# A change to a kernel

A Trainium2 kernel in raw Bass for eight cores. Each change is traced through the code before it is run; then its result is given, and at the end why.

## The inputs

From the reference program:

~~~python
D_MODEL = 1024
BATCH = 8
SEQ = 2048
DEPTH = 1
N_ATTN_HEADS = 8
HEAD_DIM = 64
D_ATTN = N_ATTN_HEADS * HEAD_DIM
D_POOL = D_MODEL - D_ATTN
POOL_WINDOWS = (2, 4, 8, 16)
N_POOL_GROUPS = len(POOL_WINDOWS)
POOL_GROUP_DIM = D_POOL // N_POOL_GROUPS
D_MIX = D_ATTN + D_POOL
D_IN_PROJ = 3 * D_ATTN + D_POOL
MOBA_BLOCK = 256
MOBA_TOPK = 3
Q_CHUNK = 128
ROPE_THETA = 10000.0
D_FF = ((8 * D_MODEL // 3 + 127) // 128) * 128
CONV_WIDTH = 3
RMS_EPS = 1e-6
NEG_INF = -1e30
kernel_name = "hybrid_moba_pool_convffn_layer"
def setup_inputs(seed: int = 0) -> dict:
    key = jax.random.key(seed)
    ks = jax.random.split(key, 16)
    f32 = jnp.float32
    def nrm(k, shape, scale):
        return jax.random.normal(k, shape, f32) * scale
    return {
        "x": nrm(ks[0], (BATCH, SEQ, D_MODEL), 1.0),
        "norm_mix_pre": 1.0 + nrm(ks[1], (DEPTH, D_MODEL), 0.05),
        "w_in": nrm(ks[2], (DEPTH, D_MODEL, D_IN_PROJ), D_MODEL ** -0.5),
        "w_pool": nrm(ks[3], (DEPTH, N_POOL_GROUPS, POOL_GROUP_DIM, POOL_GROUP_DIM), POOL_GROUP_DIM ** -0.5),
        "b_pool": nrm(ks[4], (DEPTH, D_POOL), 0.01),
        "pool_scale": 1.0 + nrm(ks[5], (DEPTH, D_POOL), 0.1),
        "w_out": nrm(ks[6], (DEPTH, D_MIX, D_MODEL), D_MIX ** -0.5),
        "norm_mix_post": 1.0 + nrm(ks[7], (DEPTH, D_MODEL), 0.05),
        "norm_ffn_pre": 1.0 + nrm(ks[8], (DEPTH, D_MODEL), 0.05),
        "w_up": nrm(ks[9], (DEPTH, D_MODEL, 2 * D_FF), D_MODEL ** -0.5),
        "conv_w": nrm(ks[10], (DEPTH, CONV_WIDTH, 1, 2 * D_FF), CONV_WIDTH ** -0.5),
        "conv_b": nrm(ks[11], (DEPTH, 2 * D_FF), 0.01),
        "w_down": nrm(ks[12], (DEPTH, D_FF, D_MODEL), D_FF ** -0.5),
        "norm_ffn_post": 1.0 + nrm(ks[13], (DEPTH, D_MODEL), 0.05),
    }
~~~

## The kernel

This version passes the check below. Parts that the changes do not touch are left out, as marked.

~~~python
import heapq
import numpy as np
from contextlib import ExitStack
import concourse.bass as bass
import concourse.mybir as mybir
from concourse.bass_utils import run_bass_kernel_spmd
from concourse.alu_op_type import AluOpType as ALU
F32 = mybir.dt.float32
BF16 = mybir.dt.bfloat16
AF = mybir.ActivationFunctionType
AX = mybir.AxisListType
S = 2048
D = 1024
NT = 16
NG = 4
H = 8
DH = 64
DFF = 2816
NPAIR = 22
NEG = -30000.0
EPS = 1e-6
SCALE = DH ** -0.5
COMPUTE = ("pe", "act", "dve", "pool")
P_ATT, P_PREP, P_SEC1, P_FFN = 0, 1000000, 2000000, 3000000
class Buf:
    def __init__(self, excl=False):
        self.w = []
        self.r = []
        self.pw = []
        self.excl = excl
        self.use = None
    def rd(self):
        return self.w + self.r if self.excl else list(self.w)
    def wr_new(self):
        deps = self.r + self.w
        self.pw = deps
        self.w = []
        self.r = []
        return list(deps)
    def wr_more(self):
        return list(self.pw)
    def all(self):
        return self.r + self.w
class Use:
    def __init__(self, cands):
        self.cands = cands
        self.ids = None
        self.ops = []
        self.left = 0
        self.b = [Buf(excl=True) for _ in cands[0]]
        for b in self.b:
            b.use = self
class Sched:
    LAT = {("act", "pe"): 0.145, ("dve", "pe"): 0.145, ("pool", "pe"): 0.145, ("pe", "act"): 0.3, ("pe", "dve"): 0.272,
# ... lines 55 to 57 left out
    SLACK = {"pool": 0.4}
    RATE = 320000.0
    CAST = 215000.0
    def __init__(self, nc, st):
        self.nc = nc
        self.st = st
        self.streams = {e: [] for e in COMPUTE + ("sp",)}
        self.sems = {e: st.enter_context(nc.semaphore("s_" + e)) for e in COMPUTE}
        self.dsem = {}
        self.ops = []
        self.order = 0
        self.base = 0
    def _collect(self, eng, rd, wr, wp, deps):
        ds = list(deps)
        for b in rd:
            ds += b.rd()
        for b in wr:
            ds += b.wr_new()
        for b in wp:
            ds += b.wr_more()
            if eng == "pe":
                ds += [h for h in b.w if "pe" in h["alts"]]
        return ds
    def _add(self, o, raw, rd, wr, wp, prio=None):
        seen = set()
        o["raw"] = [d for d in raw if id(d) not in seen and not seen.add(id(d))]
# ... lines 84 to 98 left out
    def cost(eng, n, kind):
# ... lines 100 to 122 left out
        return 0.06, 0.06
    def op(self, eng, fn, rd=(), wr=(), wp=(), deps=(), n=512, kind=None, slack=None):
        raw = self._collect(eng, rd, wr, wp, deps)
        alts = {eng: (fn,) + self.cost(eng, n, kind)}
        o = dict(kind="op", sig=False, seq=0, alts=alts, slack=0.15 if slack is None else slack)
        return self._add(o, raw, rd, wr, wp)
    def either(self, fns, n, kinds=None, **kw):
        o = self.op("act", None, n=n, **kw)
        o["alts"] = {e: (fns[e],) + self.cost(e, n, (kinds or {}).get(e)) for e in fns}
        return o
    def dma(self, queue, key, pairs, rd=(), wr=(), wp=(), deps=(), nbytes=524288, cast=False, prio=None):
        raw = self._collect(queue, rd, wr, wp, deps)
        if key not in self.dsem:
            self.dsem[key] = [self.st.enter_context(self.nc.semaphore("d_" + key)), 0]
        fn = lambda e: [e.dma_start(out=o_, in_=i_) for (o_, i_) in pairs]
        o = dict(kind="dma", key=key, sig=False, seq=0, slack=0.0, ndma=len(pairs), nbytes=nbytes, cast=cast,
                 alts={queue: (fn, (0.62 if queue == "pool" else 0.45) * len(pairs), 0.0)})
        return self._add(o, raw, rd, wr, wp, prio)
    def schedule(self):
        ops = self.ops
# ... lines 143 to 167 left out
        while done < len(ops):
            best = None
            for e in self.streams:
                while avail[e] and "t0" in avail[e][0][2]:
                    heapq.heappop(avail[e])
                while wait[e] and "t0" in wait[e][0][3]:
                    heapq.heappop(wait[e])
                if avail[e]:
# ... lines 176 to 183 left out
            t, _, e = best
            while wait[e] and wait[e][0][0] <= t + 1e-9:
                c = heapq.heappop(wait[e])
                heapq.heappush(avail[e], c[1:])
# ... lines 188 to 255 left out
    def emit(self, block):
        self.schedule()
        for e, s in self.streams.items():
            for o in s:
                best = {}
                o["deps"] = []
                for d in o["raw"]:
                    if d["kind"] == "dma":
                        o["deps"].append(d)
                    elif not (d["eng"] == "pe" and e == "pe"):
                        if d["eng"] not in best or best[d["eng"]]["pos"] < d["pos"]:
                            best[d["eng"]] = d
                for d in best.values():
                    d["sig"] = True
                    o["deps"].append(d)
        keyq = {}
        for e, s in self.streams.items():
            n = 0
            for o in s:
                if o["kind"] == "dma":
                    assert keyq.setdefault(o["key"], e) == e, "dma key used from two queues"
                    self.dsem[o["key"]][1] += 16 * o["ndma"]
                    o["seq"] = self.dsem[o["key"]][1]
                    o["sem"] = self.dsem[o["key"]][0]
                elif o["sig"]:
                    n += 1
                    o["seq"] = n
                    o["sem"] = self.sems[e]
        def make(eng):
            def body(e):
                waited = {}
                for o in self.streams[eng]:
                    need = {}
                    for d in o["deps"]:
                        k = "d_" + d["key"] if d["kind"] == "dma" else d["eng"]
                        if k not in need or need[k][1] < d["seq"]:
                            need[k] = (d["sem"], d["seq"])
                    for k, (sem, val) in need.items():
                        if waited.get(k, 0) < val:
                            e.wait_ge(sem, val)
                            waited[k] = val
                    ins = o["fn"](e)
                    if o["kind"] == "dma":
                        for i in ins:
                            i.then_inc(o["sem"], 16)
                    elif o["sig"]:
                        ins.then_inc(o["sem"], 1)
            return body
        block.sync(make("sp"))
        block.gpsimd(make("pool"))
        block.scalar(make("act"))
        block.vector(make("dve"))
        block.tensor(make("pe"))
LAST = {}
def build():
    nc = bass.Bass("TRN2", target_bir_lowering=False)
    def din(name, shape):
        return nc.dram_tensor(name, list(shape), F32, kind="ExternalInput").ap()
# ... lines 314 to 329 left out
    out_d = nc.dram_tensor("out", [S, D], F32, kind="ExternalOutput").ap()
    x1_d = nc.dram_tensor("x1s", [S, D], F32, kind="Internal").ap()
    with ExitStack() as st:
        MEM = st.enter_context(nc.sbuf_tensor("MEM", [128, 53184], F32))
        top = [0]
        def carve(n):
            a = top[0]
            top[0] += n
            assert top[0] <= 53184, top[0]
            return a
        def f32v(a, n):
            return MEM[:, a:a + n]
        def b16v(a, n):
            return MEM[:, a:a + n].bitcast(BF16)
# ... lines 344 to 349 left out
        n1a = [f32v(aWIN + 6144 + i * 1024, 1024) for i in range(2)]
        n1b = [f32v(aWIN + 6144 + i * 1024, 1024) for i in range(2)]
        KT = [b16v(aKT + i * 2048, 2048).rearrange("p (h n) -> p h n", h=8) for i in range(4)]
        wst = [f32v(a, 2048).rearrange("p (c n) -> p c n", c=8) for a in (aKT + 2048, aKT + 4096, aKT + 6144, aQT + 2048, aXS, aXS + 2048)]
        QT = [b16v(aQT + i * 2048, 2048).rearrange("p (h n) -> p h n", h=8) for i in range(2)]
        gbuf = [b16v(aST + i * 512 if i < 3 else (aKT + (i - 3) * 512 if i < 19 else aQT + 2048 + (i - 19) * 512), 512)
                for i in range(NPAIR)]
        VA = b16v(aVA, 4224).rearrange("p (t h n) -> p t h n", t=NT, h=H)
        yb = [b16v(aVA + 5184 + i * 256, 256).rearrange("p (q n) -> p q n", q=4) for i in range(2)]
        wd = [b16v(aVA + c * 512 if c < 12 else aWIN + (c - 12) * 512, 512) for c in range(NPAIR)]
        HY = b16v(aHY, 8192).rearrange("p (c n) -> p c n", c=8)
        xs = [f32v(aXS + i * 1024, 1024) for i in range(4)]
        xn = [b16v(a, 512) for a in (aXN, aXN + 512, aPT, aPT + 512)]
        rpt = [f32v(aRP + i * 1024, 1024).rearrange("p (a n) -> p a n", a=2) for i in range(2)]
        rtmp = [f32v(aRP + 2048 + i * 512, 512) for i in range(4)]
        tA = [f32v(aRP + i * 1024, 1024) for i in range(4)]
        stg = [[b16v(aST + i * 512 + s * 256, 256) for s in range(2)] for i in range(3)]
        g_fpost = f32v(aGP, 1024)
        poolA = b16v(aPL, 768).rearrange("p (a g n) -> p a g n", a=3, g=4)
        wpool = b16v(aPL + 768, 256).rearrange("p (g n) -> p g n", g=4)
        uring = b16v(aPL + 1024, 1280).rearrange("p (t n) -> p t n", t=5)
        diffs = [b16v(aPL + 2304 + i * 256, 256) for i in range(2)]
        PT = [b16v(aPT + i * 256, 256) for i in range(8)]
# ... lines 373 to 376 left out
        sm = f32v(carve(160), 160)
        sq = [sm[:, 16 * i:16 * i + 16] for i in range(3)]
        rs = [sm[:, 48 + 16 * i:64 + 16 * i] for i in range(3)]
        rv = [sm[:, 96 + 16 * i:112 + 16 * i] for i in range(3)]
        mhalf = sm[:, 144:145]
        pbs = sm[:, 148:152]
        aMK = carve(192)
# ... lines 384 to 392 left out
        MBT = MEM[0:64, aGM:aGM + 256].bitcast(BF16)
        aT8 = carve(256)
        top8 = f32v(aT8, 256).rearrange("p (a j) -> p a j", j=8)
        MB = b16v(carve(128), 128)
        aCW, aHL = aT8, aMK
        cwb = f32v(aCW, 176).rearrange("p (c k) -> p c k", c=44)
        halo = f32v(aHL, 88).rearrange("p (c k) -> p c k", c=44)
        corr = f32v(aHL + 88, 88).rearrange("p (c k) -> p c k", c=44)
        PS = [st.enter_context(nc.psum_tensor("ps%d" % i, [128, 1024], F32)) for i in range(4)]
        bk = [PS[i // 2][:, (i % 2) * 512:(i % 2) * 512 + 512] for i in range(8)]
        bkh = [b.bitcast(BF16) for b in bk]
        ALL8 = [(i,) for i in range(8)]
        HI4 = [(i,) for i in range(4, 8)]
        QKB, PVB = [(0,), (1,)], [(2,), (3,)]
        HIP = [(4, 5), (6, 7)]
        ALLP = [(2 * i, 2 * i + 1) for i in range(4)]
        rest = [ALL8]
        block = st.enter_context(nc.Block())
        sc = Sched(nc, st)
        op, dma = sc.op, sc.dma
        B = {}
        def buf(name):
            if name not in B:
                B[name] = Buf()
            return B[name]
        def W(first, b):
            return dict(wr=[b]) if first else dict(wp=[b])
        sc.base = P_PREP
        cstf = f32v(aT8, 256)
        op("pool", lambda e: e.memset(mhalf, -0.5), wr=[buf("mhalf")], n=1, kind="set")
        op("act", lambda e: e.activation(out=sm[:, 145:146], in_=mhalf, func=AF.Exp), rd=[buf("mhalf")], wr=[buf("tl")], n=1)
        def zero_rows(a, name, deps=()):
            op("dve", lambda e: e.memset(MEM[64:72, a:a + 2048], 0.0), wr=[buf(name)], deps=deps, n=1650)
# ... lines 426 to 428 left out
        def va_ones(half, deps=()):
            op("dve", lambda e: e.memset(MEM[:, aVA + 2112 * half:aVA + 2112 * half + 2112].rearrange(
                "p (a n) -> p a n", n=33)[:, :, 32:33], ones), wr=[buf("VAones%d" % half)], deps=deps, n=64)
        va_ones(0)
        op("dve", lambda e: e.memset(kmD, 0.0), wr=[buf("kmD")], n=128)
        def load_x(tt, deps=()):
            s = tt % 4
            dma("sp", "fx%d" % s, [(xs[s], x_d[tt * 128:(tt + 1) * 128, :])], wr=[buf("xs%d" % s)], deps=deps)
        def load_rope(G, deps=()):
            s = G % 2
            dma("sp", "rp%d" % s, [(rpt[s], rope_d[G])], wr=[buf("rp%d" % s)], deps=deps)
        xsrc = {}
        for tt in range(NT):
            xsrc[tt] = (xs[tt % 4], buf("xs%d" % (tt % 4)))
        for i in range(3):
            xsrc[4 + i] = (f32v(aVA + 2112 + 1024 * i, 1024), buf("x%d" % (4 + i)))
        xsrc[7] = (f32v(aGP, 1024), buf("x7"))
        def first_x(tt, deps=()):
            return dma("sp", "xf%d" % tt, [(xsrc[tt][0], x_d[tt * 128:(tt + 1) * 128, :])], wr=[xsrc[tt][1]], deps=deps)
        WCH = [("qk", i) for i in (0, 2, 1, 3)] + [("vu", i) for i in range(4)]
        wslot = [0, 1, 2, 3, 4, 5, 0, 1]
        wst_al = {}
        def load_w(n):
            kind, i = WCH[n]
            src = w_qk_d[i] if kind == "qk" else w_vu_d[i]
            k = wslot[n]
            dma("sp", "ws%d" % k, [(wst[k], src)], wr=[buf("ws%d" % k)], deps=wst_al.get(n, ()), nbytes=1048576)
        def cast_w(n):
            kind, i = WCH[n]
            st_, sb = wst[wslot[n]], buf("ws%d" % wslot[n])
            for c in range(8):
                dst = wqk[i][:, c, :] if kind == "qk" else wvu[i // 2][:, c, (i % 2) * 256:(i % 2) * 256 + 256]
                db = buf("wqk%d" % i) if kind == "qk" else buf("wvu%d" % i)
                first = c == 0
                sc.either(dict(
                    dve=lambda e, c=c, dst=dst: e.tensor_scalar(out=dst, in0=st_[:, c, :], scalar1=gcol[:, c:c + 1],
                                                                scalar2=None, op0=ALU.mult),
                    act=lambda e, c=c, dst=dst: e.activation(out=dst, in_=st_[:, c, :], func=AF.Copy,
                                                             scale=gcol[:, c:c + 1])),
                    256, dict(dve="x2", act="sb"), rd=[sb, buf("gcol")], **W(first, db))
        for tt in range(4):
            first_x(tt)
            if tt == 0:
                dma("sp", "cst", [(cstf, idtri_d.rearrange("p a n -> p (a n)"))], wr=[buf("top8")], nbytes=131072)
        op("dve", lambda e: e.tensor_copy(out=MEM[:, aCS:aCS + 128].bitcast(BF16), in_=cstf), rd=[buf("top8")], wr=[buf("cst")],
           n=256)
        dma("sp", "c0", [(gcol, gcol_d)], wr=[buf("gcol")], nbytes=4096)
        load_w(0)
        load_w(1)
        dma("sp", "rp0", [(rpt[0], rope_d[0])], wr=[buf("rp0")])
        dma("sp", "c1", [(colp, colp_d), (hm, hm_d)], wr=[buf("c1")], nbytes=8000)
        for n in range(2, 4):
            load_w(n)
        def rsqrt(i, tt):
            v, y, s = rv[i][:, tt:tt + 1], rs[i][:, tt:tt + 1], sq[i][:, tt:tt + 1]
            op("pool", lambda e: e.tensor_scalar(out=v, in0=s, scalar1=1.0 / D, scalar2=EPS, op0=ALU.mult, op1=ALU.add),
               rd=[buf("sq%d_%d" % (i, tt))], wr=[buf("rv%d_%d" % (i, tt))], kind="one")
            op("pool", lambda e: e.tensor_tensor(out=y, in0=v, in1=mhalf, op=ALU.pow),
               rd=[buf("rv%d_%d" % (i, tt)), buf("mhalf")], wr=[buf("rs%d_%d" % (i, tt))], kind="pow")
            return buf("rs%d_%d" % (i, tt))
        hT_b = [buf("hT%d" % t) for t in range(NT)]
        yT_b = [buf("yT%d" % g) for g in range(NG)]
        hT2_b = [buf("hT2_%d" % t) for t in range(NT)]
        VA_b = [buf("VA%d" % t) for t in range(NT)]
        nstg = [0]
        def prep_norm(tt):
            xa, xab = xsrc[tt]
            xi = tt if tt < 4 else tt % 2
            xb = buf("xn%d" % xi)
            op("act", lambda e: e.activation(out=xn[xi], in_=xa, func=AF.Square, accum_out=sq[0][:, tt:tt + 1]),
               rd=[xab], wr=[xb, buf("sq0_%d" % tt)], n=1024, kind="acc")
            rb = rsqrt(0, tt)
            sc.either(dict(
                dve=lambda e: e.tensor_scalar(out=xn[xi], in0=xa, scalar1=rs[0][:, tt:tt + 1], scalar2=None, op0=ALU.mult),
                act=lambda e: e.activation(out=xn[xi], in_=xa, func=AF.Copy, scale=rs[0][:, tt:tt + 1])),
                1024, dict(dve="x2", act="sb"), rd=[xab, rb], wr=[xb])
            return lambda: transposes(tt, xb, hT_b[tt], xi, 0.0 if tt < 4 else 0.8)
        def transposes(tt, xb, dst_b, xi, slack):
            u = Use(rest[0])
            for c in range(8):
                tr = op("pe", lambda e, c=c: e.transpose(out=bkh[u.ids[0]][:, c * 128:(c + 1) * 128],
                                                    in_=xn[xi][:, c * 128:(c + 1) * 128], identity=ident),
                   rd=[xb, buf("cst")], n=128, slack=slack, **W(c == 0, u.b[0]))
            def src():
                return bkh[u.ids[0]].rearrange("p (c n) -> p c n", c=8)
            dst = HY[:, :, tt * 128:(tt + 1) * 128]
            sc.either(dict(act=lambda e: e.copy(out=dst, in_=src()), dve=lambda e: e.tensor_copy(out=dst, in_=src())),
                      1024, dict(dve="x2"), rd=u.b, wr=[dst_b])
            return tr
        def qk_unit(G, kind, hg):
            wi = (0 if kind == "k" else 2) + hg
            bb = [Use(rest[0]), Use(rest[0])]
            for s in range(2):
                for c in range(8):
                    op("pe", lambda e, c=c, s=s: e.matmul(bk[bb[s].ids[0]], lhsT=wqk[wi][:, c, s * 128:(s + 1) * 128],
                                                          rhs=HY[:, c, G * 512:(G + 1) * 512], start=(c == 0), stop=(c == 7)),
                       rd=[buf("wqk%d" % wi)] + hT_b[4 * G:4 * G + 4], **W(c == 0, bb[s].b[0]))
            rb = buf("rp%d" % (G % 2))
            t_b = [buf("rt%d" % i) for i in range(4)]
            for i, (s, a) in enumerate(((0, 0), (0, 1), (1, 1), (1, 0))):
                op("dve", lambda e, i=i, s=s, a=a: e.tensor_tensor(out=rtmp[i], in0=bk[bb[s].ids[0]], in1=rpt[G % 2][:, a, :],
                                                                  op=ALU.mult),
                   rd=[bb[s].b[0], rb], wr=[t_b[i]])
            k_ = nstg[0] % 3
            nstg[0] += 1
            sb_ = [buf("stg%d_%d" % (k_, s)) for s in range(2)]
            op("pool", lambda e: e.tensor_tensor(out=stg[k_][0], in0=rtmp[0], in1=rtmp[2], op=ALU.subtract),
               rd=[t_b[0], t_b[2]], wr=[sb_[0]])
            op("pool", lambda e: e.tensor_tensor(out=stg[k_][1], in0=rtmp[3], in1=rtmp[1], op=ALU.add),
               rd=[t_b[1], t_b[3]], wr=[sb_[1]])
            if kind == "k":
                dst, db = KT[G], buf("KT%d_%d" % (G, hg))
                alias = buf("ws%d" % (G - 1)).all() if G else []
            else:
                dst, db = QT[G % 2], buf("QT%d_%d" % (G % 2, hg))
                alias = buf("ws3").all() if G == 1 else []
            for s in range(2):
                dma("pool" if G == 0 else "sp", "sg%d%d_%d" % (G == 0, k_, s), [(dst[32 * s:32 * s + 32, 4 * hg:4 * hg + 4, :], stg[k_][s])],
                    rd=[sb_[s]], deps=alias, nbytes=131072, **W(s == 0, db))
            if kind == "k":
                for s in range(2):
                    op("dve", lambda e, s=s: e.tensor_reduce(out=ksum[:, s, :], in_=stg[k_][s].rearrange("p (j n) -> p j n", j=2),
                                                             axis=AX.X, op=ALU.add),
                       rd=[sb_[s]], wr=[buf("ksum%d" % s)])
                    op("dve", lambda e, s=s: e.tensor_tensor(
                        out=kmD[:, hg, s, :, 2 * G:2 * G + 2], in0=ksum[:, s, :].unsqueeze(1).to_broadcast([128, 4, 2]),
                        in1=hm.unsqueeze(2).to_broadcast([128, 4, 2]), op=ALU.mult),
                       rd=[buf("ksum%d" % s), buf("c1")], wp=[buf("kmD")], n=8)
            return k_
        def gating(G, ks):
            u = Use(rest[0])
            def g_v():
                return bk[u.ids[0]][:, 0:256]
            def mT():
                return bkh[u.ids[0]][0:64, 512:1024]
# ... lines 564 to 572 left out
            def tab(a):
                return mk[:, a, 2 * G:2 * G + 2, :].unsqueeze(2).to_broadcast([128, 2, 16, 8])
            def v4(ap):
                return ap.rearrange("p (q r j) -> p q r j", q=2, r=16)
# ... lines 577 to 586 left out
            for q in range(2):
                op("dve", lambda e, q=q: e.tensor_tensor(
                    out=MB[:, q * 128:(q + 1) * 128].rearrange("p (i j h) -> p i h j", i=2, h=8),
                    in0=gm[:, q * 128:(q + 1) * 128].rearrange("p (i h j) -> p i h j", i=2, h=8),
                    in1=mk[:, 2, 2 * G + q, :].unsqueeze(1).unsqueeze(1).to_broadcast([128, 2, 8, 8]), op=ALU.add),
                   rd=[gmb, buf("mk")], n=800, **W(q == 0, buf("MB")))
            for i in range(4):
# ... lines 594 to 599 left out
        def vu1(tt, s):
            u = Use(rest[0])
            nh = 2 if tt < 4 else 1
            for hf in range(nh):
                ca, cb = (hf * 256, hf * 256 + 256) if nh == 2 else (0, 512)
                for c in range(8):
                    op("pe", lambda e, c=c, ca=ca, cb=cb: e.matmul(
                        bk[u.ids[0]][:, ca:cb], lhsT=HY[:, c, tt * 128:(tt + 1) * 128], rhs=wvu[s][:, c, ca:cb],
                        start=(c == 0), stop=(c == 7)),
                       rd=[buf("wvu%d" % (2 * s + q)) for q in range(2) if ca < 256 * q + 256 and cb > 256 * q] + [hT_b[tt]],
                       n=cb - ca, **W(hf == 0 and c == 0, u.b[0]))
            if s == 0:
                dst = VA[:, tt, :, 0:64]
                def src():
                    return bk[u.ids[0]].rearrange("p (h n) -> p h n", h=H)
                sc.either(dict(act=lambda e: e.copy(out=dst, in_=src()), dve=lambda e: e.tensor_copy(out=dst, in_=src())),
                          512, rd=u.b, wr=[VA_b[tt]])
            else:
                dst = uring[:, tt % 5, :]
                sc.either(dict(act=lambda e: e.copy(out=dst, in_=bk[u.ids[0]]),
                               dve=lambda e: e.tensor_copy(out=dst, in_=bk[u.ids[0]])),
                          512, rd=u.b, wr=[buf("ur%d" % (tt % 5))])
        op("pool", lambda e: e.tensor_tensor(out=pbs, in0=colp[:, 0:4], in1=colp[:, 4:8], op=ALU.mult), rd=[buf("c1")],
           wr=[buf("pbs")], kind="one")
        def pool_mix(G):
            for g in range(4):
                b = [Use(rest[0]), Use(rest[0])]
                for i in range(4):
                    tt = 4 * G + i
                    op("pe", lambda e, g=g, i=i, tt=tt, b=b: e.matmul(
                        bk[b[0].ids[0]][:, i * 128:(i + 1) * 128], lhsT=uring[:, tt % 5, g * 128:(g + 1) * 128],
                        rhs=poolA[:, 2 if tt == 0 else 0, g, :], start=True, stop=(tt == 0)),
                       rd=[buf("ur%d" % (tt % 5)), buf("poolc")], n=128, **W(i == 0, b[0].b[0]))
                    if tt > 0:
                        op("pe", lambda e, g=g, i=i, tt=tt, b=b: e.matmul(
                            bk[b[0].ids[0]][:, i * 128:(i + 1) * 128], lhsT=uring[:, (tt - 1) % 5, g * 128:(g + 1) * 128],
                            rhs=poolA[:, 1, g, :], start=False, stop=True),
                           rd=[buf("ur%d" % ((tt - 1) % 5)), buf("poolc")], wp=[b[0].b[0]], n=128)
                df = diffs[g % 2]
                op("act", lambda e, df=df, b=b: e.copy(out=df, in_=bk[b[0].ids[0]]), rd=[b[0].b[0]], wr=[buf("df%d" % (g % 2))])
                op("pe", lambda e, g=g, df=df, b=b: e.matmul(bk[b[1].ids[0]], lhsT=wpool[:, g, :], rhs=df, start=True, stop=True),
                   rd=[buf("df%d" % (g % 2)), buf("poolc")], wr=[b[1].b[0]])
                dst = HY[:, 4 + g, G * 512:(G + 1) * 512]
                sc.either(dict(
                    dve=lambda e, g=g, b=b, dst=dst: e.tensor_scalar(
                        out=dst, in0=bk[b[1].ids[0]], scalar1=colp[:, g:g + 1], scalar2=colp[:, 4 + g:5 + g],
                        op0=ALU.add, op1=ALU.mult),
                    act=lambda e, g=g, b=b, dst=dst: e.activation(
                        out=dst, in_=bk[b[1].ids[0]], func=AF.Identity, scale=colp[:, 4 + g:5 + g], bias=pbs[:, g:g + 1])),
                    512, dict(act="ptr", dve="ptr"), rd=[b[1].b[0], buf("c1"), buf("pbs")], wp=[yT_b[G]])
        def attn(G):
            nkt = 4 * G + 4
            its = [(h, kt) for h in range(H) for kt in range(nkt)]
            N = len(its)
            qu = [Use(QKB) for _ in its]
            pu = [Use(PVB) for _ in range(H)]
            def qk(n):
                h, kt = its[n]
                nd = kt - 4 * G
                c0 = max(0, nd) * 128
                u = qu[n]
                op("pe", lambda e: e.matmul(bk[u.ids[0]][:, c0:512], lhsT=KT[kt // 4][0:72, h, (kt % 4) * 128:(kt % 4) * 128 + 128],
                                            rhs=QT[G % 2][0:72, h, c0:512], start=True, stop=(nd < 0)),
                   rd=[buf("KT%d_%d" % (kt // 4, h // 4)), buf("QT%d_%d" % (G % 2, h // 4)),
                       buf("QTm%d" % (G % 2)), buf("KTind%d" % (kt // 4))], wr=u.b, n=512 - c0)
                if nd >= 0:
                    op("pe", lambda e: e.matmul(bk[u.ids[0]][:, c0:c0 + 128], lhsT=ident, rhs=tri, start=False, stop=True),
                       rd=[buf("cst")], wp=u.b, n=128)
            qk(0)
            qk(1)
            for n in range(N):
                h, kt = its[n]
                c0 = max(0, kt - 4 * G) * 128
                u, pb, p = qu[n], pu[h], n % 8
                op("act", lambda e, c0=c0, u=u, p=p: e.activation(out=PT[p][:, c0:512], in_=bk[u.ids[0]][:, c0:512], func=AF.Exp,
                                                                  scale=SCALE),
                   rd=u.b, wr=[buf("PT%d" % p)], n=512 - c0)
                for qb in range(c0 // 128, 4):
                    op("pe", lambda e, h=h, kt=kt, qb=qb, p=p, pb=pb: e.matmul(
                        bk[pb.ids[0]][:, qb * 65:qb * 65 + 65], lhsT=PT[p][:, qb * 128:qb * 128 + 128], rhs=VA[:, kt, h, 0:65],
                        start=(kt == 0 and qb == 0), stop=(kt == nkt - 1)),
                       rd=[buf("PT%d" % p), VA_b[kt], buf("VAones%d" % (kt // 8))], n=128, **W(kt == 0 and qb == 0, pb.b[0]))
                if n + 2 < N:
                    qk(n + 2)
                if kt == nkt - 1:
                    r, k = h % 2, (h // 2) % 2
                    rcb, ybb = buf("rec%d" % r), buf("yb%d" % k)
                    def pv(pb=pb):
                        return bk[pb.ids[0]][:, 0:260].rearrange("p (q n) -> p q n", q=4)
                    op("dve", lambda e, r=r, pv=pv: e.reciprocal(out=rec[:, r, :], in_=pv()[:, :, 64]),
                       rd=[pb.b[0]], wr=[rcb], n=4, kind="x8")
                    op("dve", lambda e, r=r, k=k, pv=pv: e.tensor_tensor(
                        out=yb[k][:, :, 64 * r:64 * r + 64], in0=pv()[:, :, 0:64],
                        in1=rec[:, r, :].unsqueeze(2).to_broadcast([128, 4, 64]), op=ALU.mult),
                       rd=[pb.b[0], rcb], n=256, **W(r == 0, ybb))
                    if r == 1:
                        tu = Use(HI4)
                        for qb in range(4):
                            op("pe", lambda e, qb=qb, k=k, tu=tu: e.transpose(
                                out=bkh[tu.ids[0]][:, qb * 128:qb * 128 + 128], in_=yb[k][:, qb, :], identity=ident),
                               rd=[ybb, buf("cst")], n=128, slack=0.3, **W(qb == 0, tu.b[0]))
                        dst = HY[:, h // 2, G * 512:(G + 1) * 512]
                        def src(tu=tu):
                            return bkh[tu.ids[0]][:, 0:512]
                        sc.either(dict(act=lambda e, dst=dst, src=src: e.copy(out=dst, in_=src()),
                                       dve=lambda e, dst=dst, src=src: e.tensor_copy(out=dst, in_=src())),
                                  512, dict(dve="x2"), rd=tu.b, wp=[yT_b[G]])
        x1w = [None] * NT
        bulk = []
        def ps(u):
            return PS[u.ids[0] // 2]
        last_sec = []
        def sec1(tt):
            G, s, u = tt // 4, tt % 4, Use(HIP if tt < 12 else ALLP)
            load_x(tt)
            for dh in range(2):
                for c in range(8):
                    mm = op("pe", lambda e, c=c, dh=dh: e.matmul(
                        ps(u)[:, dh * 512:(dh + 1) * 512], lhsT=HY[:, c, tt * 128:(tt + 1) * 128],
                        rhs=w_out_sb[:, c, dh * 512:(dh + 1) * 512], start=(c == 0), stop=(c == 7)),
                       rd=[yT_b[G], buf("w_out%d" % dh)], deps=last_sec if c == 0 else (), **W(c == 0, u.b[dh]))
            last_sec[:] = [mm]
            xb, nb, xsb = buf("xn%d" % (tt % 2)), buf("n1a%d" % (tt % 2)), buf("xs%d" % s)
            op("act", lambda e: e.activation(out=n1a[tt % 2], in_=ps(u)[:, :], func=AF.Square, accum_out=sq[1][:, tt:tt + 1]),
               rd=u.b, wr=[nb, buf("sq1_%d" % tt)], n=1024, kind="acc")
            rb = rsqrt(1, tt)
            op("dve", lambda e: e.scalar_tensor_tensor(out=n1a[tt % 2], in0=ps(u)[:, :], scalar=rs[1][:, tt:tt + 1], in1=g_post,
                                                       op0=ALU.mult, op1=ALU.mult),
               rd=u.b + [rb, buf("g12")], wr=[nb], n=1024)
            op("pool", lambda e: e.tensor_tensor(out=xs[s], in0=n1a[tt % 2], in1=xs[s], op=ALU.add),
               rd=[nb], wr=[xsb], n=1024)
            x1w[tt] = dma("sp", "x1w%d" % s, [(x1_d[tt * 128:(tt + 1) * 128, :], xs[s])], rd=[xsb])
            op("act", lambda e: e.activation(out=n1a[tt % 2], in_=xs[s], func=AF.Square, accum_out=sq[2][:, tt:tt + 1]),
               rd=[xsb], wr=[nb, buf("sq2_%d" % tt)], n=1024, kind="acc")
            rb2 = rsqrt(2, tt)
            op("dve", lambda e: e.scalar_tensor_tensor(out=xn[tt % 2], in0=xs[s], scalar=rs[2][:, tt:tt + 1], in1=g_fpre,
                                                       op0=ALU.mult, op1=ALU.mult),
               rd=[xsb, rb2, buf("g12")], wr=[xb], n=1024)
            transposes(tt, xb, hT2_b[tt], tt % 2, 1.0)
        tA_b = [buf("tA%d" % i) for i in range(4)]
        g_b = [buf("gb%d" % i) for i in range(NPAIR)]
        nwu = [0]
        wu_alias = [[] for _ in range(6)]
        def load_wu(n):
            s = n % 6
            dma("pool", "wu%d" % s, [(wu[s], w_up_d[n % NPAIR])], wr=[buf("wu%d" % s)], deps=wu_alias[s] if n < 6 else (),
                nbytes=1048576, cast=True)
        def up_section(g, alias_tA, alias_g, extra=None):
            prev = [None]
            halo_al = union(["mk"])
            unit = []
            for p in range(NPAIR):
                first = None
                n = g * NPAIR + p
                ws = n % 6
                for half in range(2):
# ... lines 756 to 759 left out
                    for c in range(8):
                        for tb in range(2):
                            mm = op("pe", lambda e, c=c, half=half, pr=pr, ws=ws, tb=tb: e.matmul(
                                bk[pr.ids[tb]], lhsT=wu[ws][:, c, half * 128:(half + 1) * 128],
                                rhs=HY[:, c, g * 1024 + tb * 512:g * 1024 + tb * 512 + 512],
                                start=(c == 0), stop=(c == 7)),
# ... lines 766 to 769 left out
                    unit = [mm]
                    pb = pr.b
                    op("act", lambda e, pr=pr, ch=ch, ts=ts: e.activation(
                        out=tA[ts], in_=ps(pr)[:, :], func=AF.Identity, scale=cwb[:, ch, 2:3], bias=cwb[:, ch, 3:4]),
                       rd=pb + [buf("cwb")], wr=[tA_b[ts]], deps=alias_tA if u < 4 else (), n=1024, kind="ptr")
                    op("dve", lambda e, pr=pr, ch=ch, ts=ts: e.scalar_tensor_tensor(
                        out=tA[ts][:, 1:1024], in0=ps(pr)[:, 0:1023], scalar=cwb[:, ch, 1:2], in1=tA[ts][:, 1:1024],
                        op0=ALU.mult, op1=ALU.add), rd=pb, wr=[tA_b[ts]], n=1024)
                    op("dve", lambda e, pr=pr, ch=ch, ts=ts: e.scalar_tensor_tensor(
                        out=tA[ts][:, 2:1024], in0=ps(pr)[:, 0:1022], scalar=cwb[:, ch, 0:1], in1=tA[ts][:, 2:1024],
                        op0=ALU.mult, op1=ALU.add), rd=pb, wr=[tA_b[ts]], n=1024)
                    if g == 0:
                        op("dve", lambda e, pr=pr, ch=ch: e.tensor_copy(out=halo[:, ch, :], in_=ps(pr)[:, 1022:1024]),
                           rd=pb, n=2, deps=halo_al, **W(ch == 0, buf("halo")))
                    else:
                        op("dve", lambda e, ch=ch, ts=ts: e.tensor_tensor(
                            out=tA[ts][:, 0:2], in0=tA[ts][:, 0:2], in1=corr[:, ch, :], op=ALU.add),
                           rd=[buf("corr")], wr=[tA_b[ts]], n=2)
                if n + 6 < 2 * NPAIR:
# ... lines 789 to 792 left out
                def fin(n=n, p=p):
                    tg, tv = (2 * n) % 4, (2 * n + 1) % 4
                    op("act", lambda e: e.activation(out=tA[tg], in_=tA[tg], func=AF.Silu), rd=[tA_b[tg]], wr=[tA_b[tg]],
                       deps=last_exp if n < 4 else (), n=1024, kind="sb")
                    op("pool", lambda e: e.tensor_tensor(out=gbuf[p], in0=tA[tg], in1=tA[tv], op=ALU.mult),
                       rd=[tA_b[tg], tA_b[tv]], wr=[g_b[p]], deps=alias_g(p) if g == 0 else (), n=1024)
                if prev[0] is not None:
                    prev[0]()
                prev[0] = fin
                if extra is not None:
                    extra(p)
            prev[0]()
        outs = []
        def last_tile(p, s):
            nb = [buf("n1b%d" % (i + 2)) for i in range(2)]
            for i in range(2):
                nb[i].r = buf("n1b%d" % i).all()
            n1, acc = n1b[1], [sq[1][:, 0:1], sq[1][:, 1:2]]
            part = rv[1][:, 0:1]
            for hf in range(2):
                cs = slice(hf * 512, hf * 512 + 512)
                op("act", lambda e, cs=cs, hf=hf: e.activation(out=n1b[0][:, cs], in_=ps(p)[:, cs], func=AF.Square,
                                                               accum_out=acc[hf]),
                   rd=[p.b[hf]], wr=[buf("sqx%d" % hf)], deps=buf("n1b0").all(), n=512, kind="acc")
                op("dve", lambda e, cs=cs: e.tensor_tensor(out=n1[:, cs], in0=ps(p)[:, cs], in1=g_fpost[:, cs], op=ALU.mult),
                   rd=[p.b[hf], buf("g3")], wr=[nb[hf]], deps=buf("n1b1").all(), n=512)
            op("pool", lambda e: e.tensor_scalar(out=part, in0=acc[0], scalar1=1.0 / D, scalar2=EPS, op0=ALU.mult, op1=ALU.add),
               rd=[buf("sqx0")], wr=[buf("part")], kind="one")
            op("pool", lambda e: e.tensor_scalar(out=rv[1][:, 1:2], in0=acc[1], scalar1=1.0 / D, scalar2=part, op0=ALU.mult,
                                                 op1=ALU.add), rd=[buf("sqx1"), buf("part")], wr=[buf("rvx")], kind="one")
            op("pool", lambda e: e.tensor_tensor(out=rs[1][:, 0:1], in0=rv[1][:, 1:2], in1=mhalf, op=ALU.pow),
               rd=[buf("rvx"), buf("mhalf")], wr=[buf("rsx")], kind="pow")
            for hf in range(2):
                cs = slice(hf * 512, hf * 512 + 512)
                fb = buf("fin%d" % hf)
                op("dve", lambda e, cs=cs: e.scalar_tensor_tensor(out=xs[s][:, cs], in0=n1[:, cs], scalar=rs[1][:, 0:1],
                                                                  in1=xs[s][:, cs], op0=ALU.mult, op1=ALU.add),
                   rd=[nb[hf], buf("rsx"), buf("xs%d" % s)], wr=[fb], n=512)
                outs.append(dma("sp", "of%d" % hf, [(out_d[(NT - 1) * 128:NT * 128, cs], xs[s][:, cs])], rd=[fb], nbytes=262144))
        def down(g):
            for i in range(8):
                tt = 8 * g + i
                p, s = Use(ALLP), tt % 4
                xsb = buf("xs%d" % s)
                dma("sp", "x%d" % s, [(xs[s], x1_d[tt * 128:(tt + 1) * 128, :])], wr=[xsb], deps=[x1w[tt]])
                order = [(dh, c) for c in range(NPAIR) for dh in range(2)] if i == 0 else \
                    [(dh, c) for dh in range(2) for c in range(NPAIR)]
                for dh, c in order:
                    op("pe", lambda e, c=c, dh=dh, i=i, p=p: e.matmul(
                        bk[p.ids[dh]], lhsT=gbuf[c][:, i * 128:(i + 1) * 128], rhs=wd[c][:, dh * 512:(dh + 1) * 512],
                        start=(c == 0), stop=(c == NPAIR - 1)),
                       rd=[g_b[c], buf("wd%d" % c)], **W(c == 0, p.b[dh]))
                if tt == NT - 1:
                    last_tile(p, s)
                    continue
                nb = buf("n1b%d" % (tt % 2))
                op("act", lambda e, p=p, tt=tt: e.activation(out=n1b[tt % 2], in_=ps(p)[:, :], func=AF.Square,
                                                             accum_out=sq[0][:, tt:tt + 1]),
                   rd=p.b, wr=[nb, buf("sq0_%d" % tt)], deps=n1_alias, n=1024, kind="acc")
                rb = rsqrt(0, tt)
                op("dve", lambda e, p=p, tt=tt: e.scalar_tensor_tensor(
                    out=n1b[tt % 2], in0=ps(p)[:, :], scalar=rs[0][:, tt:tt + 1], in1=g_fpost, op0=ALU.mult, op1=ALU.mult),
                   rd=p.b + [rb, buf("g3")], wr=[nb], n=1024)
                op("dve", lambda e, tt=tt, s=s: e.tensor_tensor(out=xs[s], in0=n1b[tt % 2], in1=xs[s], op=ALU.add),
                   rd=[nb], wr=[xsb], n=1024)
                outs.append(dma("sp", "o%d" % s, [(out_d[tt * 128:(tt + 1) * 128, :], xs[s])], rd=[xsb]))
        def union(names):
            return sum([buf(n).all() for n in names], [])
        def norms(G):
            sc.base = P_PREP
            late = [prep_norm(tt) for tt in range(4 * G, 4 * G + 4)] if G == 0 else []
            for f in late:
                f()
            for tt in range(4 * G, 4 * G + 4) if G else ():
                prep_norm(tt)()
        def qk_all(G):
            ks = []
            for kind, hg in (("k", 0), ("q", 0), ("k", 1), ("q", 1)):
                k_ = qk_unit(G, kind, hg)
                if kind == "q":
                    ks.append(k_)
            return ks
        def next_x(G):
            for tt in range(4 * G, 4 * G + 4):
                load_x(tt, bulk)
            load_rope(G, bulk)
        def vu(G, s):
            for tt in range(4 * G, 4 * G + 4):
                vu1(tt, s)
            if s == 1:
                yT_b[G].pw = sum([hT_b[4 * G + i].all() for i in range(4)], [])
        def prep(G):
            norms(G)
            ks = qk_all(G)
            gating(G, ks)
            vu(G, 0)
            vu(G, 1)
            if G < 3:
                next_x(G + 1)
            pool_mix(G)
# ... lines 893 to 899 left out
        for tt in range(4, 8):
# ... lines 901 to 929 left out
        sc.base = P_ATT
        attn(0)
        sc.base = P_PREP
# ... lines 933 to 937 left out
        sc.base = P_ATT
        attn(1)
        sc.base = P_PREP
# ... lines 941 to 945 left out
        sc.base = P_SEC1
# ... lines 947 to 955 left out
        sc.base = P_ATT
        attn(2)
        sc.base = P_SEC1
        for tt in range(8):
            sec1(tt)
        sc.base = P_ATT
# ... lines 962 to 971 left out
        sc.base = P_SEC1
        for tt in range(8, 12):
            sec1(tt)
        sc.base = P_FFN
# ... lines 976 to 981 left out
        def alias_g(p):
            return st_al if p < 3 else (k_al if p < 19 else q_al[1])
        def load_wd(c, dep=()):
            al = va_al if c < 12 else union(["w_out0", "w_out1", "g12"])
            dma("pool", "wd%d" % c, [(wd[c], w_down_v[:, c, :])], wr=[buf("wd%d" % c)], deps=al + list(dep), cast=True)
        def late(p):
            if p in (2, 4, 6, 8):
                sec1(11 + p // 2)
# ... lines 990 to 1036 left out
    cs = np.stack([np.cos(ang), np.sin(ang)], axis=0).astype(f)
    rope = np.repeat(cs.reshape(2, NG, 512, 32).transpose(1, 3, 0, 2), 4, axis=1)
    mk = np.zeros((3, 8, 8), f)
    for qb in range(8):
# ... lines 1041 to 1049 left out
    poolA = np.zeros((3, 4, 128, 128), f)
# ... lines 1051 to 1054 left out
        poolA[0, g] = band / w - (t == tp)
        poolA[1, g] = ((t + 128 - tp) < w) / w
        cnt = np.minimum(t + 1, w)
        poolA[2, g] = band / cnt - (t == tp)
    poolc = np.concatenate([poolA.transpose(2, 0, 1, 3).reshape(128, 1536),
                            np.asarray(inputs["w_pool"][0], f).transpose(1, 0, 2).reshape(128, 512)], axis=1)
# ... lines 1061 to 1068 left out
_NC_CACHE = {}
def kernel(**inputs):
    shared = host_prep(inputs)
    x = np.asarray(inputs["x"], np.float32)
    if "nc" not in _NC_CACHE:
        _NC_CACHE["nc"] = build()
    nc = _NC_CACHE["nc"]
    in_maps = [dict(shared, x=np.ascontiguousarray(x[b])) for b in range(8)]
    res = run_bass_kernel_spmd(nc, in_maps, core_ids=list(range(8)))
    return np.stack([r["out"] for r in res.results], axis=0).astype(np.float32)
~~~

## The check

Each version is built for the chip and then run in the instruction-level simulator with its race detector on. The run must end, and the outputs must be finite and agree with the reference within bounds. A version can fail by a data race, a semaphore race, a deadlock, NaN or inf, wrong values, a read of memory that it has not written, or a refusal by the build. The simulator fills memory that was never written with NaN and refuses most reads of bytes that still belong to an earlier tile.

## Change 1, to the kernel above

~~~diff
--- before.py
+++ after.py
@@ -403,7 +403,7 @@
         bkh = [b.bitcast(BF16) for b in bk]
         ALL8 = [(i,) for i in range(8)]
         HI4 = [(i,) for i in range(4, 8)]
-        QKB, PVB = [(0,), (1,)], [(2,), (3,)]
+        QKB, PVB = [(0,), (1,), (2,)], [(3,), (2,)]
         HIP = [(4, 5), (6, 7)]
         ALLP = [(2 * i, 2 * i + 1) for i in range(4)]
         rest = [ALL8]
@@ -480,11 +480,9 @@
         for n in range(2, 4):
             load_w(n)
         def rsqrt(i, tt):
-            v, y, s = rv[i][:, tt:tt + 1], rs[i][:, tt:tt + 1], sq[i][:, tt:tt + 1]
-            op("pool", lambda e: e.tensor_scalar(out=v, in0=s, scalar1=1.0 / D, scalar2=EPS, op0=ALU.mult, op1=ALU.add),
-               rd=[buf("sq%d_%d" % (i, tt))], wr=[buf("rv%d_%d" % (i, tt))], kind="one")
-            op("pool", lambda e: e.tensor_tensor(out=y, in0=v, in1=mhalf, op=ALU.pow),
-               rd=[buf("rv%d_%d" % (i, tt)), buf("mhalf")], wr=[buf("rs%d_%d" % (i, tt))], kind="pow")
+            y, s = rs[i][:, tt:tt + 1], sq[i][:, tt:tt + 1]
+            op("pool", lambda e: e.tensor_scalar(out=y, in0=s, scalar1=EPS, scalar2=-0.5, op0=ALU.add, op1=ALU.pow),
+               rd=[buf("sq%d_%d" % (i, tt))], wr=[buf("rs%d_%d" % (i, tt))], kind="pow")
             return buf("rs%d_%d" % (i, tt))
         hT_b = [buf("hT%d" % t) for t in range(NT)]
         yT_b = [buf("yT%d" % g) for g in range(NG)]
@@ -495,7 +493,7 @@
             xa, xab = xsrc[tt]
             xi = tt if tt < 4 else tt % 2
             xb = buf("xn%d" % xi)
-            op("act", lambda e: e.activation(out=xn[xi], in_=xa, func=AF.Square, accum_out=sq[0][:, tt:tt + 1]),
+            op("act", lambda e: e.activation(out=xn[xi], in_=xa, func=AF.Square, scale=1.0 / 32, accum_out=sq[0][:, tt:tt + 1]),
                rd=[xab], wr=[xb, buf("sq0_%d" % tt)], n=1024, kind="acc")
             rb = rsqrt(0, tt)
             sc.either(dict(
@@ -512,8 +510,10 @@
             def src():
                 return bkh[u.ids[0]].rearrange("p (c n) -> p c n", c=8)
             dst = HY[:, :, tt * 128:(tt + 1) * 128]
-            sc.either(dict(act=lambda e: e.copy(out=dst, in_=src()), dve=lambda e: e.tensor_copy(out=dst, in_=src())),
-                      1024, dict(dve="x2"), rd=u.b, wr=[dst_b])
+            fns = dict(act=lambda e: e.copy(out=dst, in_=src()), dve=lambda e: e.tensor_copy(out=dst, in_=src()))
+            if slack == 0.0:
+                del fns["dve"]
+            sc.either(fns, 1024, dict(dve="x2"), rd=u.b, wr=[dst_b])
             return tr
         def qk_unit(G, kind, hg):
             wi = (0 if kind == "k" else 2) + hg
@@ -632,9 +632,9 @@
                        rd=[buf("ur%d" % (tt % 5)), buf("poolc")], n=128, **W(i == 0, b[0].b[0]))
                     if tt > 0:
                         op("pe", lambda e, g=g, i=i, tt=tt, b=b: e.matmul(
-                            bk[b[0].ids[0]][:, i * 128:(i + 1) * 128], lhsT=uring[:, (tt - 1) % 5, g * 128:(g + 1) * 128],
-                            rhs=poolA[:, 1, g, :], start=False, stop=True),
-                           rd=[buf("ur%d" % ((tt - 1) % 5)), buf("poolc")], wp=[b[0].b[0]], n=128)
+                            bk[b[0].ids[0]][:, i * 128:i * 128 + 16], lhsT=uring[:, (tt - 1) % 5, g * 128:(g + 1) * 128],
+                            rhs=poolA[:, 1, g, 0:16], start=False, stop=True),
+                           rd=[buf("ur%d" % ((tt - 1) % 5)), buf("poolc")], wp=[b[0].b[0]], n=64)
                 df = diffs[g % 2]
                 op("act", lambda e, df=df, b=b: e.copy(out=df, in_=bk[b[0].ids[0]]), rd=[b[0].b[0]], wr=[buf("df%d" % (g % 2))])
                 op("pe", lambda e, g=g, df=df, b=b: e.matmul(bk[b[1].ids[0]], lhsT=wpool[:, g, :], rhs=df, start=True, stop=True),
@@ -678,7 +678,7 @@
                     op("pe", lambda e, h=h, kt=kt, qb=qb, p=p, pb=pb: e.matmul(
                         bk[pb.ids[0]][:, qb * 65:qb * 65 + 65], lhsT=PT[p][:, qb * 128:qb * 128 + 128], rhs=VA[:, kt, h, 0:65],
                         start=(kt == 0 and qb == 0), stop=(kt == nkt - 1)),
-                       rd=[buf("PT%d" % p), VA_b[kt], buf("VAones%d" % (kt // 8))], n=128, **W(kt == 0 and qb == 0, pb.b[0]))
+                       rd=[buf("PT%d" % p), VA_b[kt], buf("VAones%d" % (kt // 8))], n=64, **W(kt == 0 and qb == 0, pb.b[0]))
                 if n + 2 < N:
                     qk(n + 2)
                 if kt == nkt - 1:
@@ -720,7 +720,7 @@
                        rd=[yT_b[G], buf("w_out%d" % dh)], deps=last_sec if c == 0 else (), **W(c == 0, u.b[dh]))
             last_sec[:] = [mm]
             xb, nb, xsb = buf("xn%d" % (tt % 2)), buf("n1a%d" % (tt % 2)), buf("xs%d" % s)
-            op("act", lambda e: e.activation(out=n1a[tt % 2], in_=ps(u)[:, :], func=AF.Square, accum_out=sq[1][:, tt:tt + 1]),
+            op("act", lambda e: e.activation(out=n1a[tt % 2], in_=ps(u)[:, :], func=AF.Square, scale=1.0 / 32, accum_out=sq[1][:, tt:tt + 1]),
                rd=u.b, wr=[nb, buf("sq1_%d" % tt)], n=1024, kind="acc")
             rb = rsqrt(1, tt)
             op("dve", lambda e: e.scalar_tensor_tensor(out=n1a[tt % 2], in0=ps(u)[:, :], scalar=rs[1][:, tt:tt + 1], in1=g_post,
@@ -729,7 +729,7 @@
             op("pool", lambda e: e.tensor_tensor(out=xs[s], in0=n1a[tt % 2], in1=xs[s], op=ALU.add),
                rd=[nb], wr=[xsb], n=1024)
             x1w[tt] = dma("sp", "x1w%d" % s, [(x1_d[tt * 128:(tt + 1) * 128, :], xs[s])], rd=[xsb])
-            op("act", lambda e: e.activation(out=n1a[tt % 2], in_=xs[s], func=AF.Square, accum_out=sq[2][:, tt:tt + 1]),
+            op("act", lambda e: e.activation(out=n1a[tt % 2], in_=xs[s], func=AF.Square, scale=1.0 / 32, accum_out=sq[2][:, tt:tt + 1]),
                rd=[xsb], wr=[nb, buf("sq2_%d" % tt)], n=1024, kind="acc")
             rb2 = rsqrt(2, tt)
             op("dve", lambda e: e.scalar_tensor_tensor(out=xn[tt % 2], in0=xs[s], scalar=rs[2][:, tt:tt + 1], in1=g_fpre,
@@ -811,17 +811,15 @@
             part = rv[1][:, 0:1]
             for hf in range(2):
                 cs = slice(hf * 512, hf * 512 + 512)
-                op("act", lambda e, cs=cs, hf=hf: e.activation(out=n1b[0][:, cs], in_=ps(p)[:, cs], func=AF.Square,
+                op("act", lambda e, cs=cs, hf=hf: e.activation(out=n1b[0][:, cs], in_=ps(p)[:, cs], func=AF.Square, scale=1.0 / 32,
                                                                accum_out=acc[hf]),
                    rd=[p.b[hf]], wr=[buf("sqx%d" % hf)], deps=buf("n1b0").all(), n=512, kind="acc")
                 op("dve", lambda e, cs=cs: e.tensor_tensor(out=n1[:, cs], in0=ps(p)[:, cs], in1=g_fpost[:, cs], op=ALU.mult),
                    rd=[p.b[hf], buf("g3")], wr=[nb[hf]], deps=buf("n1b1").all(), n=512)
-            op("pool", lambda e: e.tensor_scalar(out=part, in0=acc[0], scalar1=1.0 / D, scalar2=EPS, op0=ALU.mult, op1=ALU.add),
-               rd=[buf("sqx0")], wr=[buf("part")], kind="one")
-            op("pool", lambda e: e.tensor_scalar(out=rv[1][:, 1:2], in0=acc[1], scalar1=1.0 / D, scalar2=part, op0=ALU.mult,
-                                                 op1=ALU.add), rd=[buf("sqx1"), buf("part")], wr=[buf("rvx")], kind="one")
-            op("pool", lambda e: e.tensor_tensor(out=rs[1][:, 0:1], in0=rv[1][:, 1:2], in1=mhalf, op=ALU.pow),
-               rd=[buf("rvx"), buf("mhalf")], wr=[buf("rsx")], kind="pow")
+            op("dve", lambda e: e.tensor_scalar(out=part, in0=acc[0], scalar1=EPS, scalar2=None, op0=ALU.add),
+               rd=[buf("sqx0")], wr=[buf("part")], n=1)
+            op("dve", lambda e: e.tensor_scalar(out=rs[1][:, 0:1], in0=acc[1], scalar1=part, scalar2=-0.5, op0=ALU.add, op1=ALU.pow),
+               rd=[buf("sqx1"), buf("part")], wr=[buf("rsx")], n=1)
             for hf in range(2):
                 cs = slice(hf * 512, hf * 512 + 512)
                 fb = buf("fin%d" % hf)
@@ -846,7 +844,7 @@
                     last_tile(p, s)
                     continue
                 nb = buf("n1b%d" % (tt % 2))
-                op("act", lambda e, p=p, tt=tt: e.activation(out=n1b[tt % 2], in_=ps(p)[:, :], func=AF.Square,
+                op("act", lambda e, p=p, tt=tt: e.activation(out=n1b[tt % 2], in_=ps(p)[:, :], func=AF.Square, scale=1.0 / 32,
                                                              accum_out=sq[0][:, tt:tt + 1]),
                    rd=p.b, wr=[nb, buf("sq0_%d" % tt)], deps=n1_alias, n=1024, kind="acc")
                 rb = rsqrt(0, tt)
~~~

### Trace

1. Hunks in order.
- `QKB, PVB`: QK candidates become banks 0, 1, 2; PV candidates become 3, 2.
- `rsqrt`: two Pool ops become one. `rv` is no longer written there, and `mhalf` is no longer read.
- `prep_norm`: Square gets `scale=1.0 / 32` (`sq[0]`).
- `transposes`: with `slack == 0.0` the copy has only the `act` alternative.
- `pool_mix`: the previous-tile matmul covers 16 columns, with cost n=64.
- PV matmul: cost n=64.
- `sec1`: two Squares scaled (`sq[1]`, `sq[2]`).
- `last_tile`: Square scaled; three Pool ops become two DVE ops on `part` and `rs[1][:, 0:1]`.
- `down`: Square scaled (`sq[0]`).

2. Banks, correctness. Can a PV group and a QK tile hold bank 2 together? Each takes it through a `Use`, whose `ids` is one candidate, and every matmul and reader indexes `bk[u.ids[0]]` or `bk[pb.ids[0]]`. Overlapping candidate lists already exist: ALL8, HI4, HIP and ALLP all include banks 4 to 7. The allocation lines in `schedule` are left out. Printed code shows only that ids are chosen per Use, with no fixed association of a list to a bank.

3. `has_written` bits in bank 2. QK issues `start=True` per tile; PV issues `start=(kt == 0 and qb == 0)` and then accumulates for nkt trips. A QK start inside an open PV group would clear its bits, but that needs both Uses to own the bank at once. Under exclusive ownership PV's own first start clears bits left by QK. The first PV matmul at qb=0 clears the whole bank, and qb=1..3 at columns 65, 130 and 195 overwrite on clear bits. For kt=0, c0=0 in every G, so all four regions are opened.

4. Banks, deadlock. Trips for G=0: nkt=4, N=32. QK(0) and QK(1) come first; at n=0 QK(2) follows, taking at most banks 0, 1, 2. PV head 0 finds 3. Head 1 starts at n=4: if 3 is still held by head 0 and 2 by QK, it waits. QK's bank is released by exp(n), which needs PT[n%8], freed by PV(n-8). At n=12, exp(12) needs PV(4), the first PV of head 1. PV(4) needs bank 3, freed by head 0's reciprocal and multiply, which depend on PV(0..3) and not on exp(12). No cycle. The other case: heads h and h+1 hold 3 and 2, leaving QK banks 0 and 1, the former supply. At the last head, n=28..31, no further PV Use is requested. The wait chain always points at earlier work. The list scheduler's choice is in left-out lines, but the resources admit progress from each state examined.

5. Pair Uses: `sec1` for tt >= 12 and `down` use ALLP, including (2, 3). These ask for both banks; (4, 5) and (6, 7) are alternatives, and attention's holds are finite.

6. Normalisation arithmetic. ACTIVATE computes func(scale*in + bias), as the Trainium skill's ScalarE page states, so Square gives x²/1024 and the accumulator gives the mean for D = 1024. Adding EPS and raising to -0.5 reproduces the old result. Does any caller keep the unscaled sum? Callers of `rsqrt`: index 0 in `prep_norm`, 1 and 2 in `sec1`, 0 in `down`. All four producers carry the scale, and the half-row producers in `last_tile` do too. None is missed or scaled twice.

7. Operands of `rsqrt`: a Pool `tensor_scalar` with two immediates on SBUF [128,1]. Pow on Pool was already used through `tensor_tensor`. It reads `sq%d_%d`, written by ACT under that name, and writes `rs%d_%d`, read by the later scaling ops. Removing the intermediate also removes a same-engine wait that served only `rv`. The reuse of `sq0_tt` in `down` takes the Pool read as a dependency through `wr_new`.

8. `last_tile`. `part` = `rv[1][:, 0:1]` is written by DVE from `acc[0]` after `sqx0`. The next op reads `acc[1]` (`sqx1`) and `part` as a pointer scalar, with immediate -0.5: (acc1 + acc0 + EPS)^-0.5, correct. Is the DVE-to-DVE read safe? The VectorE page warns that a DRAIN does not protect a [P,1] scalar. `emit` skips only the pe-to-pe case, so `part` and `rsx` both receive `wait_ge` on the DVE semaphore. Pow on DVE is new; the Trainium skill does not say it is excluded, and the shared ALU enum is accepted by both builders' calls, a residual risk.

9. Older users of those bytes: `rs[1][:, 0:1]` was written by Pool under `rs1_0` and read by DVE in `sec1(0)`. That read waited for the Pool write, and DVE later waits on many completions leading to tile 15, whose inputs derive from that work. `rv[1]` has no other writer now. `sq[1][:, 0:2]` was read by Pool in `sec1(0)` and `sec1(1)`; the chain through rs, DVE, the x1 work and the down matmuls places ACT's overwrite later.

10. `transposes`. Slack is 0.0 only for tt < 4. `either` builds alternatives from `fns` and looks kinds up with `.get(e)`, so the unused `dve` kind is harmless. `del` acts on a per-call dict, and ACT may read PSUM and write SBUF.

11. `pool_mix`, values. `poolA[1, g] = ((t + 128 - tp) < w) / w`; the largest tp is 127 and the largest w is 16, so nonzero needs t + 1 < 16, t <= 14. Columns 0:16 hold them all, provided t is the last axis. The definition of t is left out, but `poolc` moves axis 2 to partitions, the contraction axis of source tokens, leaving output t last.

12. `pool_mix`, flags. Do columns 16:128 remain in an open group, since their only matmul has stop=False when tt > 0? The PSUM page says last_mm has no effect, and a synchronised partial read is allowed. In `qk`, at nd >= 0, the passing pattern is identical: a start over c0:512 with `stop=(nd < 0)`, then a 128-column stop, then exp reads c0:512. For i=0..3 each start clears the bank's bits, but its accumulating partner follows before the next start, ordered by the `wp` PE dependencies. Earlier regions are finished by then.

13. Costs of 64 change the schedule only; dependencies are recomputed from `raw`.

14. Weighing: no fault was established. The riskiest new access is bank 2 shared by QK and PV, each through its per-Use `ids`. Pow on DVE and the hidden allocator are the remaining doubts. The forecast is a pass.

Verdict before the run: it passes the check (chance of passing: 87 in 100).

### Result

The version was refused by the build.

~~~text
AssertionError: tensor_scalar on nc.gpsimd: op0=add and op1=pow must each be one of bypass, add, subtract, mult, max, min, is_equal, is_gt, is_ge, is_le, is_lt, the Pool engine's TENSOR_SCALAR op set (neuron-cc: NCC_IXCG966 "Instruction engine check failed (Pool)"; a bit-vector op pair is a Vector-engine-only form there, NCC_IBIR766). not_equal and the bit-vector ops run on nc.vector.tensor_scalar; divide, pow, mod and abs_max on neither engine's tensor_scalar
  line 1005, in build: sc.emit(block)
  line 305, in emit: block.gpsimd(make("pool"))
  line 297, in body: ins = o["fn"](e)
  line 484, in <lambda>: op("pool", lambda e: e.tensor_scalar(out=y, in0=s, scalar1=EPS, scalar2=-0.5, op0=ALU.add, op1=ALU.pow),
~~~

## Trying a fix

The message names line 484, the Pool `tensor_scalar` in `rsqrt`, emitted through `block.gpsimd(make("pool"))`. Its pair is `op0=ALU.add`, `op1=ALU.pow`; the Pool set listed has add and no pow, so the build stops at instruction emission. The change set it off by folding `rv` and the `mhalf` power into one instruction. Step 7 took the old `tensor_tensor` power as leave for this different form. The message adds that pow is on neither engine's `tensor_scalar`, so the DVE `tensor_scalar` of `last_tile`, also add then pow, has the same slip. A repair can supply the power through the Pool `tensor_tensor` with `mhalf`, which the passing version built, and an intermediate in `rv`. The 1/32 Square scales stay, so the preparation only adds EPS, with no 1/D.

~~~diff
--- before.py
+++ after.py
@@ -481,7 +481,9 @@
             load_w(n)
         def rsqrt(i, tt):
-            y, s = rs[i][:, tt:tt + 1], sq[i][:, tt:tt + 1]
-            op("pool", lambda e: e.tensor_scalar(out=y, in0=s, scalar1=EPS, scalar2=-0.5, op0=ALU.add, op1=ALU.pow),
-               rd=[buf("sq%d_%d" % (i, tt))], wr=[buf("rs%d_%d" % (i, tt))], kind="pow")
+            v, y, s = rv[i][:, tt:tt + 1], rs[i][:, tt:tt + 1], sq[i][:, tt:tt + 1]
+            op("pool", lambda e: e.tensor_scalar(out=v, in0=s, scalar1=1.0, scalar2=EPS, op0=ALU.mult, op1=ALU.add),
+               rd=[buf("sq%d_%d" % (i, tt))], wr=[buf("rv%d_%d" % (i, tt))], kind="one")
+            op("pool", lambda e: e.tensor_tensor(out=y, in0=v, in1=mhalf, op=ALU.pow),
+               rd=[buf("rv%d_%d" % (i, tt)), buf("mhalf")], wr=[buf("rs%d_%d" % (i, tt))], kind="pow")
             return buf("rs%d_%d" % (i, tt))
         hT_b = [buf("hT%d" % t) for t in range(NT)]
@@ -819,6 +821,8 @@
             op("dve", lambda e: e.tensor_scalar(out=part, in0=acc[0], scalar1=EPS, scalar2=None, op0=ALU.add),
                rd=[buf("sqx0")], wr=[buf("part")], n=1)
-            op("dve", lambda e: e.tensor_scalar(out=rs[1][:, 0:1], in0=acc[1], scalar1=part, scalar2=-0.5, op0=ALU.add, op1=ALU.pow),
-               rd=[buf("sqx1"), buf("part")], wr=[buf("rsx")], n=1)
+            op("dve", lambda e: e.tensor_scalar(out=rv[1][:, 1:2], in0=acc[1], scalar1=part, scalar2=None, op0=ALU.add),
+               rd=[buf("sqx1"), buf("part")], wr=[buf("rvx")], n=1)
+            op("pool", lambda e: e.tensor_tensor(out=rs[1][:, 0:1], in0=rv[1][:, 1:2], in1=mhalf, op=ALU.pow),
+               rd=[buf("rvx"), buf("mhalf")], wr=[buf("rsx")], kind="pow")
             for hf in range(2):
                 cs = slice(hf * 512, hf * 512 + 512)
~~~

Every remaining `tensor_scalar` in the printed change uses mult and add, and both powers use the form that built before. DVE now overwrites `rv[1][:, 0:2]`; its earlier waits for `rs1_0` and `rs1_1` in `sec1` order the old Pool reads first. Pool waits for `rvx` before the last power. The refusal hid everything run later, so the shared bank 2 and the left-out allocator are still untested and are the main doubt. Chance of passing: 79 in 100.

The patched version passed the check.

The run confirms that the refusal is gone and that the version passes with the new bank lists and the 16-column matmul in it; no hunk was tested alone, and the patched version was not run on a chip. The lines that allocate banks are left out, so the printed text does not show whether QK and PV both took bank 2 in that run. The patch cures the fault for the check. It gives up the one-op `rsqrt` and the DVE power in `last_tile`. The forecast's "uses mult and add" is wrong for the two DVE ops there, which use `op0=ALU.add` alone.

## Why change 1 failed

The deciding rule is the builder's, as the message states it: `op0` and `op1` of a Pool `tensor_scalar` must each be in a listed set, and `pow` is not in it. The message adds that `pow` is on neither engine's `tensor_scalar`, so the DVE op in `last_tile` was illegal too, although the build stopped before reaching it. Before the change `rsqrt` kept within it: `tensor_scalar` did the multiply and the add, and a Pool `tensor_tensor` raised the result to `mhalf`.

On a chip. The build refuses this version, so no program exists and nothing reaches a chip.

The trace in hindsight. Step 7 went wrong in what it drew from "Pow on Pool was already used through `tensor_tensor`". The sentence is true, but legality in one instruction was carried over to another without a check. Step 8 repeated this for DVE with "the shared ALU enum is accepted by both builders' calls", which no printed line shows: the printed code before the change passes `ALU.pow` to no `tensor_scalar`.

The printed code gave a hint. The original filled a [128,1] tile `mhalf` with -0.5 by `memset`, where a `tensor_scalar` with an immediate exponent would have needed no such tile. That is suggestive, not proof; the rule itself is the builder's. Step 14 kept pow only on DVE as a doubt and dropped Pool, whose body is built before DVE's.

The bank and 16-column steps led to no fault; the patched version keeps both edits and passes.

To carry over. When a change moves an ALU op to another instruction or engine, check that the op is allowed in that instruction on that engine: `pow` was accepted in Pool `tensor_tensor`, but by the message it is on neither the Pool nor the Vector engine's `tensor_scalar`.
